# A change to a kernel

A Trainium2 kernel in Tile. Each change is traced through the code before it is run; then its result is given, and at the end why.

## The inputs

From the reference program:

~~~python
D_MODEL = 1024
BATCH = 1
SEQ = 512
DEPTH = 1
HEAD_DIM = 64
BLK = 128
NEG_INF = -1e30
SWA_WINDOW = 128
A_Q_HEADS = 4
A_KV_HEADS = 2
A_GROUP = A_Q_HEADS // A_KV_HEADS
A_COLS = (A_Q_HEADS + 2 * A_KV_HEADS) * HEAD_DIM
DILATED_PAIRS = ((128, 1), (512, 4), (2048, 16))
B_N_GROUPS = len(DILATED_PAIRS)
B_HEADS_PER_GROUP = 4
B_HEADS = B_N_GROUPS * B_HEADS_PER_GROUP
B_COLS = 3 * B_HEADS * HEAD_DIM
SEQ_ALIGN = BLK * max(d for _, d in DILATED_PAIRS)
C_HEADS = 8
C_NOPE = 64
C_ROPE = 32
C_V = 64
Q_LORA = 256
KV_LORA = 128
ROPE_THETA = 10000.0
C_COLS = Q_LORA + KV_LORA + C_ROPE
N_IN = A_COLS + B_COLS + C_COLS
D_MIX = A_Q_HEADS * HEAD_DIM + B_HEADS_PER_GROUP * HEAD_DIM + C_HEADS * C_V
N_BUCKETS = 32
MAX_DISTANCE = 2048
N_BIAS_HEADS = A_Q_HEADS + B_HEADS
N_GROUPS = 4
EXPERTS_PER_GROUP = 8
N_EXPERTS = N_GROUPS * EXPERTS_PER_GROUP
TOP_K = 2
D_EXPERT = 256
ROW_BLK = 256
DEEPNORM_ALPHA = (2 * DEPTH) ** 0.25
DEEPNORM_BETA = (8 * DEPTH) ** -0.25
def setup_inputs(seed=0):
    out = dict(first_inputs(seed))
    for name, value in second_inputs(seed + 1).items():
        if name != "x":
            out[name + "_2"] = value
    return out
def setup_inputs(seed=0):
    import zlib
    import numpy as np
    out = dict(_drawn_inputs(seed))
    spreads = {}
    factors = {'sinks': 8.0,
     'rel_bias': 3.714,
     'mla_q_norm': 7.32,
     'mla_kv_norm': 3.995,
     'b_route_group': 4.434,
     'b_route_expert': 3.605,
     'norm_cross_2': 8.0,
     'norm_mem_2': 8.0,
     'norm_ffn_2': 2.768,
     'ev_attn_qk_gain_2': 8.0,
     'ev_mlstm_gain_2': 5.754,
     'od_na_qk_gain_2': 8.0,
     'od_na_rpb_2': 7.076,
     'od_diff_qk_gain_2': 7.369,
     'od_diff_lambda_2': 3.546,
     'od_diff_gain_2': 7.238,
     'ca_qk_gain_2': 8.0}
    for name, (base, spread) in spreads.items():
        noise = np.random.default_rng([zlib.crc32(name.encode()), seed]).standard_normal(out[name].shape)
        drawn = base * np.exp(spread * noise) if base else spread * noise
        out[name] = jnp.asarray(drawn.astype(out[name].dtype))
    for name, factor in factors.items():
        out[name] = (out[name] * factor).astype(out[name].dtype)
    return out
~~~

## The kernel

This version passes the check below. Parts that the changes do not touch are left out, as marked.

~~~python
import heapq
import itertools
import math
import numpy as np
import concourse.bass as bass
import concourse.tile as tile
from concourse import mybir
from concourse.bass import ds
F32 = mybir.dt.float32
F32R = mybir.dt.float32r
BF16 = mybir.dt.bfloat16
I32 = mybir.dt.int32
U32 = mybir.dt.uint32
AF = mybir.ActivationFunctionType
OP = mybir.AluOpType
AX = mybir.AxisListType
PSUM = bass.MemoryType.PSUM
DRAM = bass.MemoryType.DRAM
T, D, NT, KD = 512, 1024, 4, 8
NEG = -1e30
ALPHA = 2.0 ** 0.25
NE, CAP, DE = 32, 64, 256
SLOTS = NE * CAP
MAXOVER = 15
DFF = 2816
NPAIR = DFF // 128
# ... lines 27 to 33 stand in the diff
    large = 16 + (np.log(d / np.float32(16)) / np.float32(math.log(2048 / 16)) * np.float32(16)).astype(np.int32)
    return np.where(dist < 16, dist, np.minimum(large, 31))
def _t5_bi(rel):
    n = np.abs(rel)
    d = np.maximum(n, 1).astype(np.float32)
    large = np.minimum(8 + (np.log(d / np.float32(8)) / np.float32(math.log(128 / 8)) * np.float32(8)).astype(np.int32), 15)
    return np.where(rel > 0, 16, 0) + np.where(n < 8, n, large)
def make_consts():
# ... lines 42 to 61 left out
    def oh(dist, ok, step, bucket=_t5_uni):
        o = np.zeros((128, len(dist)), f)
        b = bucket(np.maximum(dist, 0) * step)
        for i, (bb, k) in enumerate(zip(b, ok)):
# ... lines 66 to 122 left out
def layout(i):
# ... lines 124 to 152 left out
    gu = np.concatenate([i["w_expert_gate"][0], i["w_expert_up"][0]], 2).reshape(NE, 2, 4, 128, 512)
    a["w_gu"] = np.ascontiguousarray(gu.transpose(0, 1, 3, 2, 4)).reshape(NE, 2, 128, 2048)
    dn = i["w_expert_down"][0].reshape(NE, 2, 128, 1024)
# ... lines 156 to 179 left out
    for l in range(2):
# ... lines 181 to 186 left out
        cw = np.concatenate([i["ffn_conv_w_2"][l], i["ffn_conv_b_2"][l][None]], 0).reshape(4, 2, NPAIR, 128)
        a[f"cw{l}"] = np.ascontiguousarray(cw.transpose(3, 2, 1, 0)).reshape(128, -1)
        dn = i["ffn_w_down_2"][l].reshape(NPAIR, 128, 2, 512)
# ... lines 190 to 195 left out
    return bass.AP(tensor=ap.tensor, offset=ap.offset, ap=[[0, 128], [1, n]])
# ... lines 197 to 200 left out
def weave(*streams):
    live = [[0.0, g, r] for g, r in streams]
    while live:
        live.sort(key=lambda s: s[0])
        for i, s in enumerate(live):
            c = next(s[1], None)
            if c is WAIT:
                continue
            for w in live[:i]:
                w[0] = s[0]
            if c is None:
                live.remove(s)
            else:
                s[0] += c / s[2]
                yield c
            break
        else:
            yield WAIT
def pipe(units):
    units = iter(units)
    active, more = [], True
    while more or active:
# ... lines 223 to 229 left out
        for a in list(active):
# ... lines 231 to 234 left out
            if r is None:
# ... lines 236 to 242 left out
class Norm:
    def __init__(self, P, gain, n=NT, delay=6.0):
        self.P, self.gain, self.n, self.T_, self.delay = P, gain, n, None, delay
        self.todo = {}
    def start(self):
        if self.T_ is None:
            self.g = self.P.row(self.gain)
            self.T_ = self.P.new_T(8, self.n * 128)
    def part(self, t, x):
        P, nc = self.P, self.P.nc
        self.start()
        xn = P.u(D)
        ss = P.s(1)
        nc.scalar.activation(xn, x, AF.Square, accum_out=ss)
        y = P.ms_eps(ss, D, 1e-6)
        nc.vector.scalar_tensor_tensor(xn, x, y, self.g, op0=OP.mult, op1=OP.mult)
        self.todo[t] = xn
        P.later(self.delay, lambda: self.need(t))
    def need(self, t):
        if t in self.todo:
            self.P.trans(self.todo.pop(t), self.T_, 0, 8, slice(t * 128, (t + 1) * 128))
class Route:
    def __init__(self, P):
        self.P, self.xh = P, None
    def start(self):
        P, nc, d = self.P, self.P.nc, self.P.d
        if self.xh is not None:
            return
        self.xh, self.xl, self.done = [None] * NT, [None] * NT, set()
        self.wr = P.u(8, 36)
        nc.gpsimd.dma_start(self.wr, d["w_r"].rearrange("p (k c) -> p k c", c=36))
        misc = P.u(1024)
        place = [0]
        def ld(src, n):
            t = misc[:, place[0]:place[0] + n]
            place[0] += n
            nc.gpsimd.dma_start(t, src)
            return t
        cst = lambda n: ld(d["consts"][:, COFF[n][0]:COFF[n][0] + COFF[n][1]], COFF[n][1])
        self.br = ld(bc(d["b_r"], 36), 36)
        self.iota, self.iota32, self.thr, self.goff, uf = (cst(n) for n in ("iota256", "iota32", "thr7", "goff", "upper"))
        bfs = P.rp.tile([128, 2, 128], BF16, name="bfs")
# ... lines 285 to 287 left out
        self.lg = P.at()[:, :NT * 64].rearrange("p (t c) -> p t c", t=NT)
    def part(self, t, x):
        P = self.P
        self.start()
        self.xh[t], self.xl[t] = P.u(D, dt=F32R), P.u(D, dt=F32R)
        P.later(8.0, lambda: self.logits(t, x))
    def logits(self, t, x):
        P, nc = self.P, self.P.nc
        xT = P.u(8, 128)
        for b in range(0, 8, 4):
# ... lines 298 to 308 stand in the diff
    def __init__(self, tc, d):
# ... lines 310 to 316 stand in the diff
    def run(self, gen):
        stuck = 0
        for c in gen:
            stuck = stuck + 1 if c is WAIT else 0
            assert stuck < 1000, "streams wait for each other"
            self.now += 0.5 if c is WAIT else c
            while self.queue and self.queue[0][0] <= self.now:
                heapq.heappop(self.queue)[2]()
    def until(self, delay):
        t = self.now + delay
# ... lines 327 to 331 left out
    def u(self, *shape, dt=F32, p=128):
        n = int(np.prod(shape))
        t = self.up.tile([128, 1032], dt, name="u", bufs=NU)[:p, :n]
        if len(shape) == 2:
            t = t.rearrange("p (a b) -> p a b", b=shape[1])
        elif len(shape) == 3:
            t = t.rearrange("p (a b c) -> p a b c", b=shape[1], c=shape[2])
        elif len(shape) == 4:
            t = t.rearrange("p (a b c e) -> p a b c e", b=shape[1], c=shape[2], e=shape[3])
        return t
    def s(self, *shape, dt=F32, p=128):
        n = int(np.prod(shape))
        t = self.sp.tile([128, 32], dt, name="s", bufs=NS)[:p, :n]
        if len(shape) == 2:
            t = t.rearrange("p (a b) -> p a b", b=shape[1])
        return t
    def s2(self):
        return self.hp.tile([128, 128], F32, name="s2", bufs=2)
    def mm(self):
        return self.ps.tile([128, 512], F32, name="mm", bufs=4)
    def at(self):
        return self.ps.tile([128, 512], F32, name="at", bufs=4)
# ... lines 354 to 358 left out
    def row(self, ap, n=D):
# ... lines 360 to 362 left out
    def copy(self, out, in_):
        self.flip ^= 1
        if self.flip:
            self.nc.scalar.activation(out, in_, AF.Copy)
        else:
            self.nc.vector.tensor_copy(out, in_)
    def split(self, h, l, src, scale=None):
        nc = self.nc
        if scale is None:
            nc.scalar.activation(h, src, AF.Copy)
            nc.vector.tensor_sub(l, src, h)
        else:
            nc.scalar.activation(h, src, AF.Copy, scale=scale)
            nc.vector.scalar_tensor_tensor(l, src, scale, h, op0=OP.mult, op1=OP.subtract)
    def wraw(self, ap):
        t = self.wp.tile([128, 1024], F32, name="wr", bufs=NR)
        v = t[:, :int(np.prod(ap.shape[1:]))]
        self.nc.sync.dma_start(v if len(ap.shape) == 2 else v.rearrange("p (k c) -> p k c", c=ap.shape[2]), ap)
        return t
    def wsplit(self, raw, m, cw):
        nc = self.nc
        n = m * cw
        h = self.wp.tile([128, 1024], F32R, name="wh", bufs=NH)
        l = self.wp.tile([128, 1024], F32R, name="wl", bufs=NH)
        nc.scalar.activation(h[:, :n], raw[:, :n], AF.Copy)
        self.wn += 1
        (nc.gpsimd if self.wn % POOL_W == 0 else nc.vector).tensor_sub(l[:, :n], raw[:, :n], h[:, :n])
        return [(h[:, j * cw:(j + 1) * cw], l[:, j * cw:(j + 1) * cw]) for j in range(m)]
    def load(self, aps, kt, cw):
        kc = min(kt, 1024 // cw)
        parts = []
        for ap in aps:
            for k in range(0, kt, kc):
                m = min(kc, kt - k)
                raw = self.wraw(ap[:, k * cw:(k + m) * cw] if len(ap.shape) == 2 else ap[:, k:k + m])
                parts += self.wsplit(raw, m, cw)
        return parts
    def mm3(self, out, sh, sl, mh, ml, first, last):
        mm = self.nc.tensor.matmul
        mm(out, sl, mh, start=first, stop=False)
        mm(out, sh, ml, start=False, stop=False)
        mm(out, sh, mh, start=False, stop=last)
    def rsqrt(self, v):
        nc = self.nc
        y, t = self.s(*v.shape[1:], p=v.shape[0]), self.s(*v.shape[1:], p=v.shape[0])
        nc.vector.tensor_scalar(y.bitcast(I32), v.bitcast(I32), -0.5, 1597463007.0, op0=OP.mult, op1=OP.add)
        one = len(v.shape) == 2 and v.shape[1] == 1
        for i in range(3):
            if one:
                nc.vector.scalar_tensor_tensor(t, y, v, y, op0=OP.mult, op1=OP.mult)
                nc.vector.scalar_tensor_tensor(y, t, (-3.0, -12.0, -768.0)[i], y, op0=OP.add, op1=OP.mult)
            else:
                nc.vector.scalar_tensor_tensor(t, y, -0.5, y, op0=OP.mult, op1=OP.mult)
                nc.vector.tensor_mul(t, t, v)
                nc.vector.scalar_tensor_tensor(y, t, 1.5, y, op0=OP.add, op1=OP.mult)
        if one:
            nc.vector.tensor_scalar(y, y, -1.0 / 8192, None, op0=OP.mult)
        return y
    def ms_eps(self, ss, n, eps):
        v = self.s(*ss.shape[1:])
        self.nc.vector.tensor_scalar(v, ss, 1.0 / n, eps, op0=OP.mult, op1=OP.add)
        return self.rsqrt(v)
    def new_T(self, kt=8, n=T):
        m = 1024 // n
        return tuple([self.u(m, n, dt=F32R) for _ in range(kt // m)] for _ in range(2))
    def trans(self, src, T_, k0, nb, sl):
        nc = self.nc
        for b0 in range(0, nb, 4):
# ... lines 431 to 434 left out
            m = T_[0][0].shape[1]
            for b in range(0, b1 - b0, m):
                i = (k0 + b0 + b) // m
                self.split(T_[0][i][:, :, sl], T_[1][i][:, :, sl], tp[:, b:b + m])
    def trans_k(self, srcs, T_, k, perm=None):
        tp = self.at()
        for t in range(NT):
            self.nc.tensor.transpose(tp[:, t * 128:(t + 1) * 128], srcs[t], self.ident)
        h, l = self.tk(T_, k)
        if perm:
            h, l, tp = perm(h), perm(l), tp.rearrange("p (j r c) -> p j r c", j=4, c=16)
        for t in range(NT) if perm else (0,):
            if perm:
                self.split(h[:, t], l[:, t], tp[:, t])
            else:
                self.split(h, l, tp)
    def tk(self, T_, k, sl=slice(None)):
        m = next(x for x in T_[0] if x is not None).shape[1]
        return T_[0][k // m][:, k % m, sl], T_[1][k // m][:, k % m, sl]
    def tm(self, T_, ws, cw, tiles, sink, tok=None, need=None):
        for t in tiles:
            if need:
                need(t)
            o = self.mm()
            for k, w in enumerate(ws):
                h, l = self.tk(T_, k)
                if tok:
                    h, l = tok(h, t), tok(l, t)
                else:
                    h, l = h[:, t * 128:(t + 1) * 128], l[:, t * 128:(t + 1) * 128]
                self.mm3(o[:, :cw], h, l, *w, k == 0, k == len(ws) - 1)
                if k % 2 and k < len(ws) - 1:
                    yield 2 * c3(cw)
            sink(t, o[:, :cw])
            yield 2 * c3(cw)
    def fm(self, T_, ws, m, sink, need=None):
        o = self.mm()
        sw = slice(m * 128, (m + 1) * 128)
        for n in range(2 if need else 1):
            sl = slice(n * 256, (n + 1) * 256) if need else slice(None)
            if need:
                need(2 * n)
                need(2 * n + 1)
            for k, (wh, wl) in enumerate(ws):
                self.mm3(o[:, sl], wh[:, sw], wl[:, sw], *self.tk(T_, k, sl), k == 0, k == len(ws) - 1)
                if k % 2 and k < len(ws) - 1:
                    yield 2 * c3(256 if need else T)
        sink(o)
        yield 2 * c3(256 if need else T)
    def jobs(self, js):
        w = js[0][0]()
        for i, (_, go) in enumerate(js):
# ... lines 487 to 493 stand in the diff
        ws = [self.load([w[n, c]], 4, 512) for n, c in todo[:1]]
        for i, (n, c) in enumerate(todo):
            if i + 1 < len(todo):
                ws.append(self.load([w[todo[i + 1][0], todo[i + 1][1]]], 4, 512))
            if c == order[0]:
                os = [self.mm() for _ in range(NT)]
            for t in range(NT):
                while ready and not ready(c, t):
                    yield WAIT
                for k in range(4):
                    self.mm3(os[t], *self.tk(T_, c * 4 + k, slice(t * 128, (t + 1) * 128)), *ws[i][k],
                             k == 0 and c == order[0], k == 3 and c == order[-1])
                if c == order[-1]:
                    x = X[t][:, n * 512:(n + 1) * 512]
                    if alpha is None:
# ... lines 509 to 522 stand in the diff
        nc.vector.tensor_scalar(m, mv[:, 0:1], -1.0, None, op0=OP.mult)
        nc.scalar.activation(x, x, AF.Identity, bias=m)
        nc.vector.tensor_scalar(v, mv[:, 1:2], 1e-5, None, op0=OP.add)
        y = self.rsqrt(v)
        nc.vector.scalar_tensor_tensor(x, x, y, g, op0=OP.mult, op1=OP.mult)
        eng.tensor_add(x, x, b)
    def attn(self, nh, N, score, v, dv, out, bias=None, sink=None, lse=None, fin=None):
        nc = self.nc
        nm, l = lse if lse is not None else (self.s(nh), self.s(nh))
        buf = self.u(1024)
        p, pt = (b.rearrange("p (a n) -> p a n", n=N) for b in (buf[:, 0:nh * N], buf[:, nh * N:2 * nh * N]))
        sv = self.at()[:, :nh * N].rearrange("p (a n) -> p a n", n=N)
        cost = sum(score(sv[:, i], i) for i in range(nh))
        if bias is not None:
# ... lines 537 to 541 left out
        if sink is not None:
            nc.vector.tensor_tensor(nm, nm, sink, op=OP.max)
        if bias is not None:
            nc.vector.tensor_scalar(nm, nm, -1.0, None, op0=OP.mult)
        for i in range(nh):
            nc.scalar.activation(p[:, i], sv[:, i] if bias is None else p[:, i], AF.Exp, bias=nm[:, i:i + 1],
                                 accum_out=l[:, i:i + 1])
        if sink is not None:
# ... lines 550 to 554 left out
        o = yield from self.pv(p, buf[:, nh * N:2 * nh * N], v, dv)
# ... lines 556 to 558 left out
        if fin:
            fin()
        yield 0.22 * nh * N / 128, 0
    def pv(self, p, pt, v, dv):
# ... lines 563 to 566 left out
        tp = self.at()[:, :len(blocks) * 128].rearrange("p (b n) -> p b n", n=128)
        for j, (i, b) in enumerate(blocks):
            nc.tensor.transpose(tp[:, j], p[:, i, b * 128:(b + 1) * 128], self.ident)
        self.copy(pt, tp)
        yield 0.11 * len(blocks), 0
        o = self.at()[:, :nh * dv].rearrange("p (h e) -> p h e", e=dv)
        for j, (i, b) in enumerate(blocks):
# ... lines 574 to 581 left out
    def q_stack(self, dst_e, dst_o, src, scale=None):
        nc = self.nc
        for d, a, b in ((dst_e, 0, 64), (dst_o, 64, 0)):
            if scale is None:
                nc.scalar.activation(d[a:a + 64], src[a:a + 64], AF.Copy)
                nc.vector.tensor_sub(d[b:b + 64], src[a:a + 64], d[a:a + 64])
            else:
                s = scale if isinstance(scale, float) else scale[a:a + 64]
                nc.scalar.activation(d[a:a + 64], src[a:a + 64], AF.Copy, scale=s)
                nc.vector.scalar_tensor_tensor(d[b:b + 64], src[a:a + 64], s, d[a:a + 64],
                                               op0=OP.mult, op1=OP.subtract)
    def k_stack(self, h_e, h_o, l_e, l_o, src, scale=None):
# ... lines 594 to 620 left out
        nc.gpsimd.dma_start(rep, bass.AP(tensor=a.tensor, offset=a.offset, ap=[[0, 128], [L, nh], [1, L]]))
        a = rep[:, :, :]
        return bass.AP(tensor=a.tensor, offset=a.offset + 127, ap=[[nh * L - 1, 128], [L, nh], [1, cols]])
# ... lines 624 to 635 left out
    def first_mixer(self, start, done, side):
        nc, d = self.nc, self.d
        hT = self.new_T()
        xs = [self.u(D) for _ in range(NT)]
# ... lines 640 to 656 left out
        mT = [None] * 4, [None] * 4
# ... lines 658 to 684 left out
        qkc, qs, ks_, ready = [], [], [], set()
# ... lines 686 to 745 left out
        def tms(name, cw, vs, tok=None):
# ... lines 747 to 761 left out
        def band(g, p, t, bias):
# ... lines 763 to 765 left out
            kv = lambda h: p if g == 0 else h
# ... lines 767 to 831 left out
        def together():
# ... lines 833 to 835 left out
            rows = [self.u(T, p=4) for _ in range(4)]
            mx = rows[3]
            for g in range(3):
# ... lines 839 to 841 left out
                self.copy(rows[g].rearrange("p (t i) -> p t i", t=4) if g == 0 else
# ... lines 843 to 853 left out
            for i, (a, perm) in enumerate(((rows[0], 0), (rows[1], 1), (rows[2], 1), (mx, 0), (mx, 1))):
# ... lines 855 to 866 left out
            for g in (0, 2, 1):
                for f in range(2):
# ... lines 869 to 872 left out
                    if g == 0:
                        nc.scalar.activation(a, tp.rearrange("p t i -> p (t i)"), AF.Copy)
# ... lines 875 to 879 left out
            for f in range(2):
                self.split(*self.tk(mT, 2 + f), acc[:, f])
                have.add(2 + f)
        X = [self.u(D) for _ in range(NT)]
        def output():
            start()
# ... lines 886 to 895 stand in the diff
            yield from side()
            yield from output()
        yield from weave((chain(), 1.0), (attention(), RATE_M1))
        return X
    def expert_rows(self):
        nc = self.nc
        self.yd = self.dp.tile([SLOTS + 64 * MAXOVER, D], F32, name="yd")
        z = self.u(D)
        nc.gpsimd.memset(z, 0.0)
# ... lines 905 to 917 stand in the diff
            if k == 3:
                yield 1.7, 0
        a = self.u(2, 512, p=64)
        gl, gs = a[:, 0], a[:, 1]
        nc.scalar.activation(gl, g[64:128], AF.Copy)
        nc.vector.tensor_add(gs, g[0:64], gl)
        sl, h = gl[:, 0:256], gl[:, 256:512]
        nc.scalar.activation(sl, gs[:, 0:256], AF.Silu)
        nc.vector.tensor_mul(h, sl, gs[:, 256:512])
        yield 1.7, 0
        wd = [dw() for _ in range(2)]
        for j in range(2):
            nc.sync.dma_start(wd[j], dn[:, j * 1024:(j + 1) * 1024])
        tp = self.at()[:, 0:128].rearrange("p (k s) -> p k s", s=64)
        for k in range(2):
            nc.tensor.transpose(tp[:, k], h[:, k * 128:(k + 1) * 128], self.ident[0:64, 0:64])
        hs = self.hp.tile([128, 2, 64], F32, name="hs", bufs=2)
        nc.scalar.activation(hs, tp, AF.Copy)
        yield 0.2, 0
        y = self.u(D, p=64)
        for n in range(2):
            o = self.mm()
            sn = slice(n * 512, (n + 1) * 512)
            for k in range(2):
                nc.tensor.matmul(o[0:64], hs[:, k], wd[k][:, sn], start=(k == 0), stop=(k == 1))
            if n:
                nc.vector.tensor_copy(y[:, sn], o[0:64])
            else:
                nc.scalar.activation(y[:, sn], o[0:64], AF.Copy)
        nc.gpsimd.dma_start(dst, y)
        yield 3.5, 0
    def gather(self, oh, xh, xl, n, xs):
        nc = self.nc
        for k in range(8):
            g = self.at()[:, :n * 128].rearrange("p (a m) -> p a m", a=2)
            for p, x in enumerate((xh, xl)):
                for t in range(NT):
                    nc.tensor.matmul(g[:, p], x[t][:, k * 128:(k + 1) * 128], oh(t), start=(t == 0), stop=(t == NT - 1))
            self.copy(xs[k // 2][:, k % 2].rearrange("p e a s -> p a e s"), g.rearrange("p a (e s) -> p a e s", s=64))
            yield 0.86
    def new_xs(self, n):
        return [self.u(2, n, 2, 64, dt=F32R) for _ in range(4)]
# ... lines 960 to 967 left out
    def route(self, r):
# ... lines 969 to 1012 left out
        nc.vector.tensor_tensor(prod, e1h, bcol(pre[:, 0:NT], 2, 2), op=OP.mult)
# ... lines 1014 to 1025 left out
        nc.vector.tensor_tensor(prod, e1h, oe.unsqueeze(1).unsqueeze(1).to_broadcast([128, NT, 2, 32]), op=OP.mult)
# ... lines 1027 to 1029 left out
        nc.vector.scalar_tensor_tensor(dm, f2(eid), 64.0, f2(rank), op0=OP.mult, op1=OP.add)
        nc.vector.scalar_tensor_tensor(do, f2(obs), 64.0, f2(rank), op0=OP.mult, op1=OP.add)
        nc.vector.tensor_scalar(do, do, float(SLOTS - 64), None, op0=OP.add)
# ... lines 1033 to 1035 left out
        r.slot = sm("slot", NT * 2)
        nc.vector.tensor_add(r.slot, dm, do)
        r.sloti = sm("sloti", NT * 2, dt=I32)
        nc.vector.tensor_copy(r.sloti, r.slot)
# ... lines 1040 to 1055 left out
        r.gate, dv, s1 = sm("gate", NT, 2), sm("dv", NT, 1), sm("s1", NT, 1)
# ... lines 1057 to 1060 left out
        nc.vector.tensor_mul(r.gate[:, :, 0:1], s1, pg)
        nc.vector.tensor_mul(r.gate[:, :, 1:2], r.gate[:, :, 0:1], dv)
        yield from self.until(8.0)
    def over(self, r, dw):
        nc, tc, d = self.nc, self.tc, self.d
        base = self.rp.tile([128, 1], F32, name="base")
        nc.vector.memset(base, float(SLOTS))
        n = nc.values_load(r.nbl[0:1, 0:1], min_val=0, max_val=MAXOVER)
        with tc.For_i(0, n, 1) as i:
            er = nc.sync.value_load(r.ebi[0:1, ds(i, 1)], min_val=0, max_val=NE - 1)
            df = self.s(NT * 2)
            nc.vector.tensor_scalar(df, r.slot, base, None, op0=OP.subtract)
            xs = self.new_xs(1)
            for _ in self.gather(self.onehot(r.iota[:, 0:64], df, 64), r.xh, r.xl, 1, xs):
                pass
            gu = [d["w_gu"][ds(er, 1), c].rearrange("a p f -> (a p) f") for c in range(2)]
            for _ in self.expert(self.pick(xs, 0), gu, d["w_dn"][ds(er, 1)].rearrange("a p f -> (a p) f"),
                                 self.yd[ds(SLOTS + i * 64, 64), :], dw):
                pass
            nc.vector.tensor_scalar(base, base, 64.0, None, op0=OP.add)
    def pick(self, xs, e):
        return lambda k: xs[k // 2][:, k % 2, e].rearrange("p a s -> p (a s)")
    def moe(self, r, start, done):
        nc, d = self.nc, self.d
        ring, count = [self.u(1024) for _ in range(4)], itertools.count()
        dw = lambda: ring[next(count) % 4]
        def routing():
            for t in range(NT):
# ... lines 1089 to 1095 stand in the diff
                while begun[0] < 4 * (q - 1):
                    yield WAIT
                x = self.new_xs(4)
                yield from self.gather(self.onehot(r.iota, r.dg[:, q], 256), r.xh, r.xl, 4, x)
# ... lines 1100 to 1131 stand in the diff
        v3 = lambda a: a.rearrange("p (h e) -> p h e", e=e)
        sq = self.u(n * e)
        nc.scalar.activation(sq, o, AF.Square)
        ss = self.s(n)
        nc.vector.tensor_reduce(ss, v3(sq), AX.X, OP.add)
        y = self.ms_eps(ss, e, 1e-6)
        nc.vector.tensor_mul(v3(dst), v3(o), bcol(y, e, 2))
    def head_T(self, kn, dst, sl, scale):
        nc = self.nc
        tp = self.at().rearrange("p (b n) -> p b n", n=128)
        for h in range(4):
            nc.tensor.transpose(tp[:, h], kn[:, h * 128:(h + 1) * 128], self.ident)
        for i in range(2):
            nc.scalar.activation(dst[i][:, :, sl], tp[:, 2 * i:2 * i + 2], AF.Copy, scale=scale)
    def mem_norm(self, l):
        if l not in self.mem:
            N = self.mem[l] = Norm(self, self.d["norm_mem"][l:l + 1], n=2, delay=25.0)
            for t in range(2):
                m = self.u(D)
# ... lines 1151 to 1156 stand in the diff
        nc, d = self.nc, self.d
        kT = self.u(4, 256)
        kTs = [kT[:, 0:2], kT[:, 2:4]]
        v = self.u(2, 512)
        self.kv[l] = kT, v
        g = self.s(2)
        nc.gpsimd.dma_start(g, d[f"ca_g{l}"])
        N = self.mem_norm(l)
        def on_k(t, o):
# ... lines 1166 to 1175 stand in the diff
            kvd = self.dp.tile([128, 2, 1024], F32, name="kv1")
            for i, x in enumerate((kT, v)):
                nc.gpsimd.dma_start(kvd[:, i], x.rearrange("p a b -> p (a b)"))
            self.kv[l] = kvd
    def cross(self, X, l, N, start, done):
        nc, d = self.nc, self.d
        yield from self.mem_kv(l)
        if isinstance(self.kv[l], tuple):
            kT, v = self.kv[l]
        else:
            kT, v = self.u(4, 256), self.u(2, 512)
            for i, x in enumerate((kT, v)):
                nc.gpsimd.dma_start(x.rearrange("p a b -> p (a b)"), self.kv[l][:, i])
        g, gs = self.s(2), self.s(1)
        nc.gpsimd.dma_start(g, d[f"ca_g{l}"])
        nc.vector.tensor_scalar(gs, g[:, 0:1], 128.0 ** -0.5, None, op0=OP.mult)
        qT = [self.u(2, T) for _ in range(2)]
        mT = self.new_T(4)
        have, outs = set(), set()
        def on_q(t, o):
            qn = self.u(512)
            self.head_rms(o, 4, 128, qn)
            def fn():
                self.head_T(qn, qT, slice(t * 128, (t + 1) * 128), gs)
                self.later(1.5, lambda: have.add(t))
            self.later(4.0, fn)
        def trans(y, t):
            yield 0, 2
            self.trans(y, mT, 0, 4, slice(t * 128, (t + 1) * 128))
            outs.add(t)
            yield 0.44, 0
        def units():
            for t in range(NT):
                while t not in have:
                    yield WAIT
                sl = slice(t * 128, (t + 1) * 128)
# ... lines 1212 to 1219 left out
        def chain():
            wo = [self.load([d[f"ca_o{l}"][0, 0]], 4, 512)]
            yield from self.tm(N.T_, self.load([d[f"ca_q{l}"][c] for c in range(2)], 4, 512), 512, range(NT), on_q, need=N.need)
            start()
            yield from self.proj(mT, d[f"ca_o{l}"], X, done=lambda t: done(t, X[t]), ready=lambda c, t: t in outs)
        yield from weave((chain(), 1.0), (pipe(units()), RATE_CA))
        return X
    def ffn(self, X, l, N, start, done):
        nc, d = self.nc, self.d
        cw = self.u(NPAIR, 2, 4)
        nc.gpsimd.dma_start(cw, d[f"cw{l}"].rearrange("p (i s j) -> p i s j", s=2, j=4))
        half = NPAIR // 2
        up = lambda i: self.load([d[f"up{l}"][i]], 8, 256)
        def down(hf, n):
            return [(hf, n, c) for c in range(0, half, 4)]
        def ldown(hf, n, c):
            k0 = hf * half + c
            kt = min(4, half - c)
            return self.load([d[f"down{l}"][n, k0:k0 + kt].rearrange("k p c -> p k c")], kt, 512)
        ws = up(0)
        for hf in range(2):
            gs = []
            for i in range(hf * half, (hf + 1) * half):
# ... lines 1243 to 1252 left out
                ws = w2
# ... lines 1254 to 1262 left out
            for j, (_, n, c) in enumerate(todo):
# ... lines 1264 to 1278 left out
                ws = w2
# ... lines 1280 to 1284 left out
    def trans_unit(self, srcs, mT, k, have, lag=0, perm=None):
# ... lines 1286 to 1291 left out
    def stack_q(self, srcs, scale=None, perm=None):
        nc = self.nc
        Q = self.u(2, T, dt=F32R)
        tp = self.at()
# ... lines 1296 to 1304 left out
    def stack_k(self, srcs, scale=None):
        nc = self.nc
        KH, KL = self.u(2, T, dt=F32R), self.u(2, T, dt=F32R)
        tp = self.at()
# ... lines 1309 to 1312 left out
    def even(self, X, N, start, done):
# ... lines 1314 to 1389 left out
        def qk(c):
            def go(w):
                dst = (qm if c < 2 else km)
# ... lines 1393 to 1412 left out
        def tms(name, cw, sink, need=None):
            return (lambda: self.load([d[name][c] for c in range(2)], 4, cw)), \
                (lambda w: self.tm(N.T_, w, cw, range(NT), sink, need=need))
        mT = [None] * 4, [None] * 4
        have = set()
        def chain():
# ... lines 1419 to 1421 left out
            yield from self.proj(mT, d["ev_out"], X, done=lambda t: done(t, X[t]),
                                 ready=lambda c, t: set(range(4 * c, 4 * c + 4)) <= have)
# ... lines 1424 to 1471 left out
        def mlstm():
# ... lines 1473 to 1476 left out
            def load(h):
                mb = self.u(2, T)
                a = md[:, :, :]
                nc.gpsimd.dma_start(mb, bass.AP(tensor=a.tensor, offset=a.offset + h * 2 * T, ap=[[0, 128], [T, 2], [1, T]]))
                return mb
# ... lines 1482 to 1500 left out
            def values(h, t):
# ... lines 1502 to 1512 left out
                dn = self.s(2)
# ... lines 1514 to 1565 left out
    def odd(self, X, N, start, done):
# ... lines 1567 to 1588 left out
        mT = [None] * 4, [None] * 4
        have, ready = set(), {}
        toks = {}
        def tok(j, c0, cw, need=None):
# ... lines 1593 to 1623 left out
        def chain():
# ... lines 1625 to 1628 left out
            yield from self.proj(mT, d["od_out"], X, done=lambda t: done(t, X[t]), order=[1, 0],
                                 ready=lambda c, t: set(range(4 * c, 4 * c + 4)) <= have)
# ... lines 1631 to 1672 left out
        def na_bias(p):
            a = self.na_rep[:, :, :]
            bias = [self.u(3, 256) for _ in range(2)]
            for i in range(2):
                for ty in range(3):
                    src = bass.AP(tensor=a.tensor, offset=a.offset + (2 * p + i) * 16 * 192 + 143 - 8 * ty,
# ... lines 1679 to 1694 left out
        full = lambda *ks: all(len(ready.get(k, ())) == NT for k in ks)
        def units():
# ... lines 1697 to 1715 left out
            for p in range(4):
# ... lines 1717 to 1727 left out
                yield self.trans_unit([oc[:, j].rearrange("p h e -> p (h e)") for j in range(4)], mT, p, have, 3,
                                      perm=lambda m: m.rearrange("p (r j c) -> p j r c", j=4, c=16))
                bias = nx
        yield from weave((chain(), 1.0), (pipe(units()), RATE_O))
        return X
    def all(self, stages, out, xin):
# ... lines 1734 to 1736 left out
                pass
            def part(s, t, x):
                nc.sync.dma_start(out[t * 128:(t + 1) * 128, :], x)
        st = []
        for s in stages:
            if s == "moe":
                st.append(Route(self))
            elif s != "m1":
                l = int(s[-1]) if s[-1].isdigit() else int(s == "odd")
                st.append(Norm(self, d["norm_" + {"e": "mix", "o": "mix", "c": "cross", "f": "ffn"}[s[0]]][l:l + 1]))
            else:
                st.append(None)
        st.append(Out())
        X = None
        if xin is not None:
            X = [self.u(D) for _ in range(NT)]
            for t in range(NT):
                nc.sync.dma_start(X[t], xin[t * 128:(t + 1) * 128, :])
                st[0].part(t, X[t])
        if stages[0] == "odd":
            self.odd_tables()
        for i, s in enumerate(stages):
            if list(stages[i + 1:i + 2]) == ["odd"]:
                self.later(100.0, self.odd_tables)
            nx = st[i + 1]
# ... lines 1762 to 1771 stand in the diff
                    self.expert_rows()
                X = yield from self.moe(st[i], nx.start, nx.part)
            elif s == "even":
                X = yield from self.even(X, st[i], nx.start, nx.part)
            elif s == "odd":
                X = yield from self.odd(X, st[i], nx.start, nx.part)
            elif s[:2] == "ca":
                X = yield from self.cross(X, int(s[2]), st[i], nx.start, nx.part)
            else:
                X = yield from self.ffn(X, int(s[3]), st[i], nx.start, nx.part)
def program(tc, d, out, stages=("m1", "moe", "even", "ca0", "ffn0", "odd", "ca1", "ffn1"), xin=None):
    nc = tc.nc
    P = Prog(tc, d)
    with tc.tile_pool(name="cst", bufs=1) as cst, tc.tile_pool(name="wp", bufs=1) as P.wp, \
            tc.tile_pool(name="sp", bufs=1) as P.sp, tc.tile_pool(name="rp", bufs=1) as P.rp, \
            tc.tile_pool(name="hp", bufs=1) as P.hp, \
            tc.tile_pool(name="up", bufs=1) as P.up, tc.tile_pool(name="ps", bufs=1, space=PSUM) as P.ps, \
            tc.tile_pool(name="dp", bufs=1, space=DRAM) as P.dp, \
            tc.manual_schedule(engines={mybir.EngineType.PE}):
        P.ident = cst.tile([128, 128], F32, name="ident")
        nc.sync.dma_start(P.ident, d["consts"][:, COFF["ident"][0]:COFF["ident"][0] + 128])
        P.run(P.all(stages, out, xin))
        P.flush()
def kernel(**inputs):
# ... lines 1796 to 1802 left out
    out = nc.dram_tensor("out_0", (T, D), F32, kind="ExternalOutput").ap()
# ... lines 1804 to 1806 left out
    return r.results[0]["out_0"].reshape(1, T, D)
~~~

## The check

Each version is built for the chip and then run in the instruction-level simulator with its race detector on. The run must end, and the outputs must be finite and agree with the reference within bounds. A version can fail by a data race, a semaphore race, a deadlock, NaN or inf, wrong values, a read of memory that it has not written, or a refusal by the build. The simulator fills memory that was never written with NaN and refuses most reads of bytes that still belong to an earlier tile. Tile gives a tile its slot at its first write; tiles of one tag take their slots in the order in which the code first writes them, while other ready work may be reordered; a deadlock over slots is found when the kernel is built.

## Change 1, to the kernel above

~~~diff
--- before.py
+++ after.py
@@ -27,7 +27,7 @@
 NU, NS, NR, NH, POOL_W = 33, 64, 4, 5, 4
 RATE_M1, DELAY_K, RATE_CA = 0.8, 4.0, 1.0
 RATE_G, RATE_L, RATE_O = 0.6, 0.6, 0.6
-HEADS_L = 3
+HEADS_L, MEM_AT = 3, 22
 LAM_INIT = 0.8 - 0.6 * math.exp(-0.3)
 def _t5_uni(dist):
     d = np.maximum(dist, 1).astype(np.float32)
@@ -298,11 +298,12 @@
             tp = P.at().rearrange("p (k n) -> p k n", n=128)
             for k in range(4):
                 nc.tensor.transpose(tp[:, k], x[:, (b + k) * 128:(b + k + 1) * 128], P.ident)
-            P.copy(xT[:, b:b + 4], tp)
+            nc.scalar.activation(xT[:, b:b + 4], tp, AF.Copy)
         def products():
             for k in range(8):
                 nc.tensor.matmul(self.lg[:, t, 0:36], xT[:, k], self.wr[:, k], start=(k == 0), stop=(k == 7))
-            P.split(self.xh[t], self.xl[t], x)
+            nc.scalar.activation(self.xh[t], x, AF.Copy)
+            (nc.vector if t == NT - 1 else nc.gpsimd).tensor_sub(self.xl[t], x, self.xh[t])
             self.done.add(t)
         P.later(2.0, products)
 class Prog:
@@ -310,7 +311,7 @@
         self.tc, self.nc, self.d = tc, tc.nc, d
         self.flip = self.wn = 0
         self.now, self.queue, self.seq = 0.0, [], 0
-        self.kv, self.mem = {}, {}
+        self.kv, self.mem, self.mem_w = {}, {}, {}
     def later(self, delay, fn):
         self.seq += 1
         heapq.heappush(self.queue, (self.now + delay, self.seq, fn))
@@ -487,7 +488,7 @@
             w2 = js[i + 1][0]() if i + 1 < len(js) else None
             yield from go(w)
             w = w2
-    def proj(self, T_, w, X, alpha=None, done=None, order=None, ready=None):
+    def proj(self, T_, w, X, alpha=None, done=None, order=None, ready=None, half=None):
         nc = self.nc
         order = order or list(range(w.shape[1]))
         todo = [(n, c) for n in range(2) for c in order]
@@ -509,14 +510,17 @@
                         nc.vector.tensor_add(x, os[t], x)
                     else:
                         nc.vector.scalar_tensor_tensor(x, x, alpha, os[t], op0=OP.mult, op1=OP.add)
+                    if half:
+                        half(t, n)
                     if n and done:
                         done(t)
                 yield 4 * c3(512)
-    def layer_norm(self, x, g, b, eng):
-        nc = self.nc
-        st = self.s(2, 6)
-        for i in range(2):
-            nc.vector.bn_stats(st[:, i], x[:, i * 512:(i + 1) * 512])
+    def layer_norm(self, x, g, b, eng, st=None):
+        nc = self.nc
+        if st is None:
+            st = self.s(2, 6)
+            for i in range(2):
+                nc.vector.bn_stats(st[:, i], x[:, i * 512:(i + 1) * 512])
         mv = self.s(2)
         nc.vector.bn_aggr(mv, st)
         v, m = self.s(1), self.s(1)
@@ -886,10 +890,13 @@
             for t in range(NT):
                 nc.gpsimd.dma_start(X[t], d["x"][t * 128:(t + 1) * 128, :])
             g, b = self.row(d["ln1_g"]), self.row(d["ln1_b"])
+            st = [self.s(2, 6) for _ in range(NT)]
+            def half(t, n):
+                nc.vector.bn_stats(st[t][:, n], X[t][:, n * 512:(n + 1) * 512])
             def fin(t):
-                self.layer_norm(X[t], g, b, nc.gpsimd if t % 2 else nc.vector)
+                self.layer_norm(X[t], g, b, nc.gpsimd if t < 2 else nc.vector, st[t])
                 done(t, X[t])
-            yield from self.proj(mT, d["w_out"], X, alpha=ALPHA, done=fin, order=[1, 0],
+            yield from self.proj(mT, d["w_out"], X, alpha=ALPHA, done=fin, half=half, order=[1, 0],
                                  ready=lambda c, t: set(range(4 * c, 4 * c + 4)) <= have)
         def chain():
             yield from products()
@@ -905,13 +912,16 @@
         for r in range(SLOTS, SLOTS + 64 * MAXOVER, 128):
             m = min(128, SLOTS + 64 * MAXOVER - r)
             nc.gpsimd.dma_start(self.yd[r:r + m, :], z[0:m])
-    def expert(self, xs, gu, dn, dst, dw):
-        nc = self.nc
-        g = self.mm()
+    def gate_up(self, gu):
         ws = []
         for c in range(2):
             for j in range(2):
                 ws += self.wsplit(self.wraw(gu[c][:, j * 1024:(j + 1) * 1024]), 2, 512)
+        return ws
+    def expert(self, xs, gu, dn, dst, dw, ws=None):
+        nc = self.nc
+        ws = ws or self.gate_up(gu)
+        g = self.mm()
         for k in range(8):
             nc.tensor.matmul(g, xs(k), ws[k][1], start=(k == 0), stop=False)
             nc.tensor.matmul(g, xs(k), ws[k][0], start=False, stop=(k == 7))
@@ -1089,7 +1099,13 @@
                 while t not in r.done:
                     yield WAIT
             yield from self.route(r)
-        yield from routing()
+        gu = lambda e: [d["w_gu"][e, c] for c in range(2)]
+        first = []
+        def ahead():
+            yield from self.mem_kv(1, True)
+            first.append(self.gate_up(gu(0)))
+        yield from weave((ahead(), 1.0), (routing(), 1.0))
+        self.over(r, dw)
         xs, begun, X = {}, [0], [self.u(D) for _ in range(NT)]
         def gathers():
             for q in range(8):
@@ -1100,32 +1116,31 @@
                 xs[q] = x
             for t in range(NT):
                 nc.gpsimd.tensor_add(X[t], r.xh[t], r.xl[t])
+                nc.scalar.activation(X[t], X[t], AF.Copy, scale=ALPHA)
         def units():
             for e in range(NE):
                 while e // 4 not in xs:
                     yield WAIT
                 begun[0] = e + 1
-                yield self.expert(self.pick(xs[e // 4], e % 4), [d["w_gu"][e, c] for c in range(2)], d["w_dn"][e],
-                                  self.yd[e * 64:(e + 1) * 64, :], dw)
+                if e == MEM_AT:
+                    self.mem_norm(0)
+                yield self.expert(self.pick(xs[e // 4], e % 4), gu(e), d["w_dn"][e],
+                                  self.yd[e * 64:(e + 1) * 64, :], dw, first.pop() if e == 0 else None)
         yield from weave((pipe(units()), 7.2), (gathers(), 1.8))
-        self.over(r, dw)
         start()
+        self.mem_load(0)
         g2, b2 = self.row(d["ln2_g"]), self.row(d["ln2_b"])
-        def combine():
-            for t in range(NT):
-                x = X[t]
-                ys = [self.u(D) for _ in range(2)]
-                for k in range(2):
-                    nc.gpsimd.indirect_dma_start(
-                        out=ys[k], out_offset=None, in_=self.yd[:, :],
-                        in_offset=bass.IndirectOffsetOnAxis(ap=r.sloti[:, 2 * t + k:2 * t + k + 1], axis=0))
-                nc.scalar.activation(ys[0], ys[0], AF.Copy, scale=r.gate[:, t, 0:1])
-                nc.vector.scalar_tensor_tensor(x, x, ALPHA, ys[0], op0=OP.mult, op1=OP.add)
-                nc.vector.scalar_tensor_tensor(x, ys[1], r.gate[:, t, 1:2], x, op0=OP.mult, op1=OP.add)
-                self.layer_norm(x, g2, b2, nc.gpsimd if t % 2 else nc.vector)
-                done(t, x)
-                yield 0.0
-        yield from weave((combine(), 1.0), (self.mem_kv(1, True), 1.0))
+        ys = [self.u(D) for _ in range(2 * NT)]
+        for i, y in enumerate(ys):
+            nc.gpsimd.indirect_dma_start(out=y, out_offset=None, in_=self.yd[:, :],
+                                         in_offset=bass.IndirectOffsetOnAxis(ap=r.sloti[:, i:i + 1], axis=0))
+        for t in range(NT):
+            x = X[t]
+            for k in range(2):
+                nc.vector.scalar_tensor_tensor(x, ys[2 * t + k], r.gate[:, t, k:k + 1], x, op0=OP.mult, op1=OP.add)
+            self.layer_norm(x, g2, b2, nc.gpsimd if t < NT - 1 else nc.vector)
+            done(t, x)
+        yield from self.mem_kv(0)
         return X
     def head_rms(self, o, n, e, dst):
         nc = self.nc
@@ -1151,6 +1166,8 @@
                 self.nc.gpsimd.dma_start(m, self.d["mem"][t * 128:(t + 1) * 128, :])
                 N.part(t, m)
         return self.mem[l]
+    def mem_load(self, l):
+        self.mem_w[l] = self.load([self.d[f"ca_kv{l}"][0, c] for c in range(2)], 4, 512)
     def mem_kv(self, l, park=False):
         if l in self.kv:
             return
@@ -1166,10 +1183,9 @@
             kn = self.u(512)
             self.head_rms(o, 4, 128, kn)
             self.later(6.0, lambda: self.head_T(kn, kTs, slice(t * 128, (t + 1) * 128), g[:, 1:2]))
-        w = d[f"ca_kv{l}"]
-        ld = lambda i: lambda: self.load([w[i, c] for c in range(2)], 4, 512)
+        ld = lambda i: lambda: self.load([d[f"ca_kv{l}"][i, c] for c in range(2)], 4, 512)
         yield from self.jobs([
-            (ld(0), lambda ws: self.tm(N.T_, ws, 512, range(2), on_k, need=N.need)),
+            (lambda: self.mem_w.pop(l, None) or ld(0)(), lambda ws: self.tm(N.T_, ws, 512, range(2), on_k, need=N.need)),
             (ld(1), lambda ws: self.tm(N.T_, ws, 512, range(2), lambda t, o: self.copy(v[:, t], o)))])
         if l and park:
             yield from self.until(6.0)
@@ -1762,10 +1778,10 @@
             if s == "m1":
                 def side():
                     if "moe" in stages:
-                        yield from self.mem_kv(0)
+                        self.mem_norm(1)
+                    yield 0.0
                 if "moe" in stages:
                     self.later(70.0, self.expert_rows)
-                    self.later(150.0, lambda: self.mem_norm(0))
                 X = yield from self.first_mixer(nx.start, nx.part, side)
             elif s == "moe":
                 if i == 0:
~~~

### Trace

1. Hunks in order.
- H1: adds `MEM_AT = 22`.
- H2: the `xT` copy goes to ScalarE; the split of `x` into `xh`, `xl` is written out, with the subtraction on GpSimd for t = 0..2.
- H3: dict `mem_w`.
- H4, H5: `proj` gains `half`; `layer_norm` accepts `st`.
- H6: four `st` tiles of tag `s`, filled per half.
- H7: `gate_up` is split out of `expert`; tags `wr`, `wh`, `wl`, `mm`.
- H8: `mem_kv(1, True)` and `gate_up(gu(0))` are woven with routing; `self.over` moves ahead of the experts.
- H9: X scaled by ALPHA early; `mem_norm(0)` at e = 22; `mem_load(0)`; eight `ys` of tag `u`; `mem_kv(0)` after the combine.
- H10, H11: `mem_load`, and its use in `mem_kv`.
- H12: `side` calls `mem_norm(1)`; the delayed `mem_norm(0)` goes.

2. H2. `nc.scalar.activation(xT[:, b:b + 4], tp, AF.Copy)` is one arm of `copy`: ScalarE reads PSUM, writes SBUF, which is legal. `tensor_sub(self.xl[t], x, self.xh[t])` on GpSimd has three SBUF operands of tag `u`. The operand kinds (F32R out, F32 and F32R in) equal those of the GpSimd arm in `wsplit`. `xh[t]` is written one line before it is read. No PSUM operand reaches GpSimd.

3. H4 to H6. For n = 0, `half(t, 0)` follows the write of `X[t][:, 0:512]` and fills `st[t][:, 0]`; for n = 1 it fills `st[t][:, 1]`, then `done(t)` runs `bn_aggr`. Both halves are written before the read. Can the four `s` tiles exhaust NS = 64? They live across one `proj`, and four of 64 is small. The statistics cover the same values as before.

4. H7. `gate_up` makes 2 × 2 = 4 calls of `wsplit`. Each call takes one `wh` and one `wl` tile, and `bufs=NH` is 5. One expert's gate and up weights therefore hold 4 of 5 `wh` slots and 4 of 5 `wl` slots until its matmuls `ws[k][0]`, `ws[k][1]` for k = 0..7 have run. Moving `g = self.mm()` below the load changes nothing, since a slot is given at first write.

5. H8, order of first writes on `wh`. `weave` ends only when both streams end, so `first.append(self.gate_up(gu(0)))` is traced before `self.over(r, dw)`. Name those tiles A0..A3. Their readers are the matmuls of expert 0, reached through `first.pop() if e == 0`, inside `weave((pipe(units()), 7.2), ...)`, which is traced after `over`. A0 serves k = 0, 1; A1 k = 2, 3; A2 k = 4, 5; A3 k = 6, 7.

6. The loop body in `over`. It calls `self.expert(self.pick(xs, 0), gu, ..., dw)` with no `ws`, so `ws = ws or self.gate_up(gu)` takes four more tiles per tag, B0..B3. Can they be placed while A0..A3 are held?
- B0 takes the fifth `wh` slot: 5 of 5 in use.
- B1 needs a slot. A0..A3 are unread. B0 is freed only after the body's matmuls k = 0, 1.
- Those need `xs` from the in-loop gather, slot `g` of tag `mm` and B0 of both tags. None depends on A0..A3, so they can run and free B0.
- B1 then reuses that slot, is read at k = 2, 3, and passes it to B2, then B3.
The four body tiles can cycle through one free slot if a release inside the body takes effect before the next split.

7. Does a cross-engine cycle block that rotation? ScalarE writes B0 (`wh`), then waits for the slot for B1. The PE keeps program order under `manual_schedule`: gather matmuls, then k = 0..7. The gather's `self.copy` calls alternate between ScalarE and VectorE, and Tile reorders ready work outside the PE, so they do not stand behind the waiting B1. For `wr`, `bufs=NR` is 4, and A's raw tiles were freed by their splits, so four raw loads fit. Matmul k = 0 reads `ws[0][1]` in `wl` B0, written by `tensor_sub` from raw and `wh` B0; both exist. The chain split B0, k = 0, 1, split B1, k = 2, 3, split B2, k = 4, 5, split B3, k = 6, 7 has no back edge. Serial, yet live. The count 4 + 4 = 8 against 5 does not give a deadlock, because the eight are never needed together.

8. After the loop, expert 0 reads A0..A3, and expert 1's first split takes the fifth slot; the rest follow expert 0's matmuls. Are earlier holders gone? The `mem_kv(1)` loads: `jobs` calls `ld(1)` before `go(w)`; each `load` of two `aps` with kt = 4, cw = 512 has kc = 2, four tiles. Their readers are `tm` matmuls traced inside `ahead`, before A0..A3, so those slots drain first.

9. `mem_load(0)` takes four tiles C0..C3, read by `tm` in the final `mem_kv(0)`. Between them stand the combine and `done(t, x)`, which is `Norm.part`; no `wsplit` appears there. In `jobs`, `pop(l, None)` returns C, then `ld(1)` asks for four more: one fits, three wait on PE matmuls of job 0. Job 0 with t = 0, 1 reads all of C for both tiles and calls `need(t)`, whose `split` uses ScalarE and VectorE. `mem_norm(0)` ran at e = 22 with delay 25; nine experts at over 7 units each remain, scaled by `c / 7.2` in `weave`, with gathers at 0.86 / 1.8 × 8 each. Tile reorders ready work outside the PE, so the `split` instructions of `need` are not held by the waiting splits. `on_k` is in the same position.

10. DRAM `yd`. `expert_rows` zeroes rows SLOTS onward at time 70 of the first mixer; `over` writes rows 2048 + 64 i afterwards, experts write rows 0..2047, and the gathers read `self.yd[:, :]` last. `ring` is created before `over`. `r.slot`, `r.nbl`, `r.ebi` come from `route`, finished by the `weave`.

11. Values in H9. Old: x = ALPHA·x + g0·y0 + g1·y1. New: X scaled once, then `ys[2t + k]` times `r.gate[:, t, k]` added, with `sloti` column i = 2t + k: t = 0 uses 0, 1; t = 3 uses 6, 7. The sum is the same.

12. Tag `u`, NU = 33. Across `over`: `xh`, `xl` 8, `misc` 1, `ring` 4 at most, `xs` 4, one-hot and `a`, `y` a few; layer 1's `kT`, `v` are parked in DRAM. During experts: 8 + 4 + 1 + up to 8 `xs` + about 5, plus from e = 22 the norm's `g`, two `m`, two `xn`, four `T_`: 35 at the worst overlap, but `m` frees after `part`, and the last `xs` groups drain. X is first written after the gathers. At the combine: X 4, `ys` 8, rows 3, memory `T_` 4, next `T_` 8, `xn` up to 4: 31, with `ys` freeing as t advances. During `output` of the first mixer, `mem_norm(1)` adds, among others, two `xn` and four `T_`, and the readers of the `T_` now lie in `moe`; the other holders in `first_mixer` are left out, so that total cannot be formed.

13. H12. `side` remains a generator through `yield 0.0`. `self.kv[0]` is set by `mem_kv(0)` before `cross` reads it.

14. Weighing. No operand, value or unwritten read fault appears. The riskiest new item is A0..A3 held across the `For_i` in `over`, leaving one `wh` and one `wl` slot; it is closed by `NH` = 5 and the k-ordered reads of `ws[k]`, provided slots rotate inside the body, on which the Trainium skill does not say anything. Next is pressure on `u` in step 12. Either would show as a deadlock at build, but neither follows from the printed lines. The forecast is a pass.

Verdict before the run: it passes the check (chance of passing: 57 in 100).

### Result

The version deadlocked.

~~~text
DeadlockException: Deadlock detected!
Tile wh_3985 (needed by I-3866, BassTileLoopBlock from kernel.py::1079) is waiting for a slot of tag 'wh' (without tag= or offset=, a tile's tag is its name) of pool 'wp' (bufs=5); only 4 of that tag's slots are held (by wh_3828, wh_3834, wh_3840, wh_3846), but this control-flow block can't start until as many are free as its body uses.
If the tiles on a line above must be live at the same time, raise bufs= for their tag or give some of them another tag.
  line 1820, in kernel: with tile.TileContext(nc) as tc:
~~~

## Trying a fix

The message says that the loop block I-3866 cannot start: wh_3828, wh_3834, wh_3840 and wh_3846 hold 4 of the 5 `wh` slots. These are the four tiles of `first.append(self.gate_up(gu(0)))`, the line that sets the fault off. Their readers are expert 0's matmuls, traced after `self.over(r, dw)`. The body of its `For_i` calls `gate_up`, four `wsplit` calls, so it needs four free slots at entry and finds one. Rotation inside the body cannot help. `wl` has the same count. A repair must leave both tags free at loop entry. Moving the prefetch behind `over`, still ahead of the gathers, does so, keeps `over` before the experts, and needs no larger `NH`, whose space cannot be totalled from the printed lines.

~~~diff
--- before.py
+++ after.py
@@ -1101,10 +1101,7 @@
             yield from self.route(r)
         gu = lambda e: [d["w_gu"][e, c] for c in range(2)]
-        first = []
-        def ahead():
-            yield from self.mem_kv(1, True)
-            first.append(self.gate_up(gu(0)))
-        yield from weave((ahead(), 1.0), (routing(), 1.0))
+        yield from weave((self.mem_kv(1, True), 1.0), (routing(), 1.0))
         self.over(r, dw)
+        first = [self.gate_up(gu(0))]
         xs, begun, X = {}, [0], [self.u(D) for _ in range(NT)]
         def gathers():
~~~

At loop entry the only earlier `wh` and `wl` tiles are those of `mem_kv(1, True)`, whose matmuls are traced before the loop, so all five slots of each tag can be free against a need of four. The prefetch then holds four until expert 0 reads them, with no loop between. The remaining risk is one that the first fault hid: pressure on `u` around e = 22, near 33 by estimate, or on the other tags of the loop body. A pass is the likelier outcome. Chance of passing: 72 in 100.

The patched version passed the check.

The run confirms that freeing the slots before the loop cures the fault for the check, with `NH` and `NU` unchanged; the patched version was not run on a chip. "the only earlier `wh` and `wl` tiles" is false: `proj` in the first mixer loads such tiles too, with readers also traced before the loop. "A repair must leave both tags free at loop entry" asks too much: as many free slots as the body uses are enough, and four of each tag cover its four tiles. Given up is the overlap of expert 0's weight loads and splits with routing. Returning `over` behind the experts is another place to mend, not run.

## Why change 1 failed

The deciding rule comes from the message: a control-flow block cannot start until as many slots of a tag are free as its body uses. With the PE held to program order by `manual_schedule`, tiles whose last readers are PE instructions traced after the block keep their slots while it waits, however the body's own tiles might rotate.

Before the change, `over` ran after all experts, with no prefetched weights outstanding.

On a chip. The build stops while the instructions are being ordered, so no program exists and nothing reaches a chip.

The trace in hindsight. Step 6 reached the right place and counted correctly, 4 held of 5, then went wrong: "The four body tiles can cycle through one free slot if a release inside the body takes effect before the next split." That condition was never checked, and the bullets by which B0 takes the fifth slot and B1 reuses it are false for a block that cannot start with one slot free. Step 7 treated the body as straight-line code and closed with "The count 4 + 4 = 8 against 5 does not give a deadlock", which is false for this block. Step 14 repeated the proviso, called the risk closed by `NH` = 5 and the k-ordered reads, which is false, claimed that a deadlock did not follow, and forecast a pass on builder behaviour that it had not established.

The printed code showed the danger: `with tc.For_i(0, n, 1) as i:` is a runtime loop, its body takes four `wh` tiles, and step 5 had already placed the readers of A0..A3 after it. The pressure on `u` from step 12 did not stop the patched version, which passed with `NU` still 33.

To carry over. When a change keeps tiles live across a `For_i` loop or another control-flow block, add up per tag the slots held at its entry by tiles that its body does not use and the slots its body uses, and compare the sum with `bufs`. Slots are not tiles: this body takes at least nine `at` tiles, eight in `gather` and one in `expert`, with `bufs=4`, and the patched version passed. Do not assume that the body's tiles rotate through the slots left over: the block waits until as many are free as its body uses.
